# SBUF placement of the convolution input tiles and of the attention probability tiles, with an explicit slot list for the latter

A Trainium2 kernel in Tile, reviewed for correctness before it was run.

## The reference

~~~python
import math
import jax, jax.numpy as jnp
from jax import lax
import numpy as np
D_MODEL = 1024
BATCH = 1
SEQ = 2048
DEPTH = 1
DEC_BATCH = 1
DEC_SEQ = 256
PAST_LEN = 128
MIX_WIDTH = D_MODEL
MLA_HEADS = 8
QK_NOPE_DIM = 64
QK_ROPE_DIM = 32
V_HEAD_DIM = 64
Q_LORA_RANK = 256
KV_LORA_RANK = 128
KV_A_DIM = KV_LORA_RANK + QK_ROPE_DIM
QK_HEAD_DIM = QK_NOPE_DIM + QK_ROPE_DIM
MLA_WIDTH = MLA_HEADS * V_HEAD_DIM
ROPE_THETA = 10000.0
Q_BLOCK = 128
SSD_HEADS = 8
SSD_HEAD_DIM = 64
SSD_WIDTH = SSD_HEADS * SSD_HEAD_DIM
SSD_GROUPS = 2
HEADS_PER_GROUP = SSD_HEADS // SSD_GROUPS
D_STATE = 128
D_CONV = 5
CHUNK = 128
CONV_DIM = SSD_WIDTH + 2 * SSD_GROUPS * D_STATE
D_IN_PROJ = Q_LORA_RANK + KV_A_DIM + SSD_WIDTH + CONV_DIM + 2 * SSD_HEADS
IN_SPLITS = [Q_LORA_RANK,
             Q_LORA_RANK + KV_A_DIM,
             Q_LORA_RANK + KV_A_DIM + SSD_WIDTH,
             Q_LORA_RANK + KV_A_DIM + SSD_WIDTH + CONV_DIM]
D_FF = -(-8 * D_MODEL // (3 * 256)) * 256
EPS = 1e-6
kernel_name = 'hymba_mla_ssd_bidir_encoder'
def rms_norm(x, g):
    xf = x.astype(jnp.float32)
    y = xf * lax.rsqrt(jnp.mean(xf * xf, axis=-1, keepdims=True) + EPS)
    return (y * g.astype(jnp.float32)).astype(x.dtype)
def rope_tables(seq):
    pos = jnp.arange(seq, dtype=jnp.float32)
    inv = ROPE_THETA ** (-jnp.arange(0, QK_ROPE_DIM, 2, dtype=jnp.float32) / QK_ROPE_DIM)
    ang = pos[:, None] * inv[None, :]
    return jnp.cos(ang), jnp.sin(ang)
def apply_rope(x, cos, sin):
    x1, x2 = jnp.split(x.astype(jnp.float32), 2, axis=-1)
    c = cos[None, :, None, :]
    s = sin[None, :, None, :]
    return jnp.concatenate([x1 * c - x2 * s, x1 * s + x2 * c], axis=-1).astype(x.dtype)
def mla_mixer(q_lat, kv_lat, q_a_norm_g, w_q_b, kv_a_norm_g, w_kv_b):
    b, s, _ = q_lat.shape
    q = (rms_norm(q_lat, q_a_norm_g) @ w_q_b).reshape(b, s, MLA_HEADS, QK_HEAD_DIM)
    q_nope, q_rope = jnp.split(q, [QK_NOPE_DIM], axis=-1)
    c_kv, k_rope = jnp.split(kv_lat, [KV_LORA_RANK], axis=-1)
    kv = (rms_norm(c_kv, kv_a_norm_g) @ w_kv_b).reshape(b, s, MLA_HEADS, QK_NOPE_DIM + V_HEAD_DIM)
    k_nope, v = jnp.split(kv, [QK_NOPE_DIM], axis=-1)
    cos, sin = rope_tables(s)
    q_rope = apply_rope(q_rope, cos, sin)
    k_rope = apply_rope(k_rope[:, :, None, :], cos, sin)[:, :, 0, :]
    scale = QK_HEAD_DIM ** -0.5
    nb = s // Q_BLOCK
    def to_blocks(t):
        return t.reshape(b, nb, Q_BLOCK, *t.shape[2:]).swapaxes(0, 1)
    def attend(blk):
        qn, qr = blk
        logits = (jnp.einsum('bqhd,bkhd->bhqk', qn, k_nope, preferred_element_type=jnp.float32)
                  + jnp.einsum('bqhr,bkr->bhqk', qr, k_rope, preferred_element_type=jnp.float32)) * scale
        p = jax.nn.softmax(logits, axis=-1).astype(v.dtype)
        return jnp.einsum('bhqk,bkhd->bqhd', p, v)
    o = lax.map(attend, (to_blocks(q_nope), to_blocks(q_rope)))
    return o.swapaxes(0, 1).reshape(b, s, MLA_WIDTH)
def decay_matrix(a_cs):
    L = a_cs.shape[-1]
    diff = a_cs[..., :, None] - a_cs[..., None, :]
    mask = jnp.tril(jnp.ones((L, L), dtype=bool))
    return jnp.exp(jnp.where(mask, diff, -jnp.inf))
def ssd_scan(x, dt, a, bmat, cmat):
    bsz, l, h, p = x.shape
    n = bmat.shape[-1]
    c = l // CHUNK
    xdt = (x * dt[..., None]).reshape(bsz, c, CHUNK, h, p)
    a_cs = jnp.cumsum((dt * a).reshape(bsz, c, CHUNK, h).transpose(0, 1, 3, 2), axis=-1)
    bc = bmat.reshape(bsz, c, CHUNK, h, n)
    cc = cmat.reshape(bsz, c, CHUNK, h, n)
    scores = jnp.einsum('bclhn,bcshn->bchls', cc, bc) * decay_matrix(a_cs)
    y_diag = jnp.einsum('bchls,bcshp->bclhp', scores, xdt)
    decay_to_end = jnp.exp(a_cs[..., -1:] - a_cs).transpose(0, 1, 3, 2)[..., None]
    chunk_states = jnp.einsum('bclhn,bclhp->bchpn', bc * decay_to_end, xdt)
    chunk_decay = jnp.exp(a_cs[..., -1])
    def step(state, inp):
        st, dec = inp
        return state * dec[..., None, None] + st, state
    init = jnp.zeros((bsz, h, p, n), jnp.float32)
    _, states_in = lax.scan(step, init, (chunk_states.swapaxes(0, 1), chunk_decay.swapaxes(0, 1)))
    states_in = states_in.swapaxes(0, 1)
    decay_from_start = jnp.exp(a_cs).transpose(0, 1, 3, 2)[..., None]
    y_off = jnp.einsum('bclhn,bchpn->bclhp', cc * decay_from_start, states_in)
    return (y_diag + y_off).reshape(bsz, l, h, p)
def ssd_mixer(z, xbc, dt_raw, conv_w, conv_b, dt_bias, a_log, d_skip, ssd_norm_g):
    b, s, _ = xbc.shape
    pad = D_CONV // 2
    xbc = lax.conv_general_dilated(xbc, conv_w[:, None, :], window_strides=(1,),
                                   padding=[(pad, pad)], dimension_numbers=('NWC', 'WIO', 'NWC'),
                                   feature_group_count=CONV_DIM) + conv_b
    xbc = jax.nn.silu(xbc.astype(jnp.float32))
    xs, bm, cm = jnp.split(xbc, [SSD_WIDTH, SSD_WIDTH + SSD_GROUPS * D_STATE], axis=-1)
    xs = xs.reshape(b, s, SSD_HEADS, SSD_HEAD_DIM)
    bm = jnp.repeat(bm.reshape(b, s, SSD_GROUPS, D_STATE), HEADS_PER_GROUP, axis=2)
    cm = jnp.repeat(cm.reshape(b, s, SSD_GROUPS, D_STATE), HEADS_PER_GROUP, axis=2)
    dt = jax.nn.softplus(dt_raw.astype(jnp.float32).reshape(b, s, 2, SSD_HEADS)
                         + dt_bias.astype(jnp.float32))
    a = -jnp.exp(a_log.astype(jnp.float32))
    y_fwd = ssd_scan(xs, dt[:, :, 0], a[0], bm, cm)
    flip = lambda t: t[:, ::-1]
    y_bwd = flip(ssd_scan(flip(xs), flip(dt[:, :, 1]), a[1], flip(bm), flip(cm)))
    y = y_fwd + y_bwd + xs * d_skip.astype(jnp.float32)[:, None]
    y = y.reshape(b, s, SSD_WIDTH) * jax.nn.silu(z.astype(jnp.float32))
    return rms_norm(y, ssd_norm_g).astype(z.dtype)
def encoder_layer(x, attn_norm_g, w_in, q_a_norm_g, w_q_b, kv_a_norm_g, w_kv_b,
                  conv_w, conv_b, dt_bias, a_log, d_skip, ssd_norm_g, attn_out_norm_g,
                  w_out, ffn_norm_g, w_gate, w_up, w_down):
    h = rms_norm(x, attn_norm_g)
    q_lat, kv_lat, z, xbc, dt_raw = jnp.split(h @ w_in, IN_SPLITS, axis=-1)
    mla_out = rms_norm(mla_mixer(q_lat, kv_lat, q_a_norm_g, w_q_b, kv_a_norm_g, w_kv_b),
                       attn_out_norm_g)
    ssd_out = ssd_mixer(z, xbc, dt_raw, conv_w, conv_b, dt_bias, a_log, d_skip, ssd_norm_g)
    x = x + jnp.concatenate([mla_out, ssd_out.astype(mla_out.dtype)], axis=-1) @ w_out
    h = rms_norm(x, ffn_norm_g)
    return x + (jax.nn.silu(h @ w_gate) * (h @ w_up)) @ w_down
def encoder_trunk(x, layer_params, final_norm_g):
    for l in range(DEPTH):
        x = encoder_layer(x, *[p[l] for p in layer_params])
    return rms_norm(x, final_norm_g)
def setup_inputs(seed: int = 0) -> dict:
    key = jax.random.key(seed)
    ks = jax.random.split(key, 24)
    f32 = jnp.float32
    def dense(k, fan_in, fan_out):
        return jax.random.normal(k, (DEPTH, fan_in, fan_out), f32) * fan_in ** -0.5
    def gain(k, n):
        return 1.0 + 0.01 * jax.random.normal(k, (DEPTH, n), f32)
    dt0 = jnp.exp(jax.random.uniform(ks[10], (DEPTH, 2, SSD_HEADS), f32,
                                     math.log(1e-3), math.log(1e-1)))
    return {
        'x_prompt': jax.random.normal(ks[0], (BATCH, SEQ, D_MODEL), f32),
        'x_sample': jax.random.normal(ks[1], (DEC_BATCH, DEC_SEQ, D_MODEL), f32),
        'attn_norm_g': gain(ks[2], D_MODEL),
        'w_in': dense(ks[3], D_MODEL, D_IN_PROJ),
        'q_a_norm_g': gain(ks[4], Q_LORA_RANK),
        'w_q_b': dense(ks[5], Q_LORA_RANK, MLA_HEADS * QK_HEAD_DIM),
        'kv_a_norm_g': gain(ks[6], KV_LORA_RANK),
        'w_kv_b': dense(ks[7], KV_LORA_RANK, MLA_HEADS * (QK_NOPE_DIM + V_HEAD_DIM)),
        'conv_w': jax.random.normal(ks[8], (DEPTH, D_CONV, CONV_DIM), f32) * D_CONV ** -0.5,
        'conv_b': 0.01 * jax.random.normal(ks[9], (DEPTH, CONV_DIM), f32),
        'dt_bias': dt0 + jnp.log(-jnp.expm1(-dt0)),
        'a_log': jnp.log(jax.random.uniform(ks[11], (DEPTH, 2, SSD_HEADS), f32, 1.0, 16.0)),
        'd_skip': gain(ks[12], SSD_HEADS),
        'ssd_norm_g': gain(ks[13], SSD_WIDTH),
        'attn_out_norm_g': gain(ks[14], MLA_WIDTH),
        'w_out': dense(ks[15], MIX_WIDTH, D_MODEL),
        'ffn_norm_g': gain(ks[16], D_MODEL),
        'w_gate': dense(ks[17], D_MODEL, D_FF),
        'w_up': dense(ks[18], D_MODEL, D_FF),
        'w_down': dense(ks[19], D_FF, D_MODEL),
        'final_norm_g': 1.0 + 0.01 * jax.random.normal(ks[20], (D_MODEL,), f32),
    }
def reference(x_prompt, x_sample, attn_norm_g, w_in, q_a_norm_g, w_q_b, kv_a_norm_g, w_kv_b,
              conv_w, conv_b, dt_bias, a_log, d_skip, ssd_norm_g, attn_out_norm_g, w_out,
              ffn_norm_g, w_gate, w_up, w_down, final_norm_g):
    layer_params = (attn_norm_g, w_in, q_a_norm_g, w_q_b, kv_a_norm_g, w_kv_b,
                    conv_w, conv_b, dt_bias, a_log, d_skip, ssd_norm_g, attn_out_norm_g,
                    w_out, ffn_norm_g, w_gate, w_up, w_down)
    y_prompt = encoder_trunk(x_prompt, layer_params, final_norm_g)
    y_sample = encoder_trunk(x_sample, layer_params, final_norm_g)
    return (y_prompt, y_sample)
_first_inputs = setup_inputs
def setup_inputs(seed=0):
    import zlib
    import numpy as np
    out = dict(_first_inputs(seed))
    spreads = {}
    factors = {'attn_norm_g': 4.678,
     'q_a_norm_g': 8.0,
     'kv_a_norm_g': 5.274,
     'conv_b': 22.922,
     'd_skip': 64.0,
     'ssd_norm_g': 47.099,
     'attn_out_norm_g': 48.713,
     'ffn_norm_g': 32.574,
     'final_norm_g': 34.662}
    for name, (base, spread) in spreads.items():
        noise = np.random.default_rng([zlib.crc32(name.encode()), seed]).standard_normal(out[name].shape)
        drawn = base * np.exp(spread * noise) if base else spread * noise
        out[name] = __import__('jax').numpy.asarray(drawn.astype(out[name].dtype))
    for name, factor in factors.items():
        out[name] = (out[name] * factor).astype(out[name].dtype)
    return out
_narrow_inputs = setup_inputs
def setup_inputs(seed=0):
    out = dict(_narrow_inputs(seed))
    wider = {'d_skip': 12.0,
     'ssd_norm_g': 6.65,
     'attn_out_norm_g': 6.67,
     'ffn_norm_g': 4.53,
     'final_norm_g': 6.62}
    for name, times in wider.items():
        mean = out[name].mean()
        out[name] = (mean + times * (out[name] - mean)).astype(out[name].dtype)
    return out
_drawn_inputs = setup_inputs
def setup_inputs(seed=0):
    import zlib
    import numpy as np
    out = dict(_drawn_inputs(seed))
    spreads = {}
    factors = {'d_skip': 8.0}
    for name, (base, spread) in spreads.items():
        noise = np.random.default_rng([zlib.crc32(name.encode()), seed]).standard_normal(out[name].shape)
        drawn = base * np.exp(spread * noise) if base else spread * noise
        out[name] = __import__('jax').numpy.asarray(drawn.astype(out[name].dtype))
    for name, factor in factors.items():
        out[name] = (out[name] * factor).astype(out[name].dtype)
    return out
~~~

## The kernel before

This version passed the check below.

Parts that the change does not touch are left out, as marked.

~~~python
import math
from collections import deque
from contextlib import ExitStack
import numpy as np
import concourse.bass as bass
import concourse.tile as tile
from concourse import mybir
from concourse._compat import with_exitstack
F32 = mybir.dt.float32
F32R = mybir.dt.float32r
I32 = mybir.dt.int32
AF = mybir.ActivationFunctionType
ALU = mybir.AluOpType
AX = mybir.AxisListType
PSUM = bass.MemoryType.PSUM
DRAM = bass.MemoryType.DRAM
P = 128
D = 1024
KD = D // P
NH = 8
NOPE, ROPE, VD = 64, 32, 64
QKD = NOPE + ROPE
QL, KVL = 256, 128
SH, SP, NG, NST = 8, 64, 2, 128
SW = SH * SP
NTAP = 5
CONVD = SW + 2 * NG * NST
FF = 2816
NF = FF // P
EPS = 1e-6
WA = QL + KVL + ROPE + 2 * SH
SCALE = QKD ** -0.5
MAGIC = float(0x5F3759DF)
GRID = 1.5 * 2.0 ** 11
@with_exitstack
def hymba_kernel(ctx: ExitStack, tc: tile.TileContext, io, seqs, dbg=None):
    nc = tc.nc
    T = sum(x.shape[0] for x, _ in seqs)
    NT = T // P
    tile_src, tile_dst, tile_pos, seq_tiles = [], [], [], []
    for x, y in seqs:
        first = len(tile_src)
        n = x.shape[0] // P
        seq_tiles.append((first, n))
        for i in range(n):
            tile_src.append(x[i * P:(i + 1) * P, :])
            tile_dst.append(y[i * P:(i + 1) * P, :])
            tile_pos.append(i)
    def blocks(size):
        out = []
        for first, n in seq_tiles:
            for i in range(0, n, size):
                out.append((first + i, min(size, n - i)))
        return out
    def falling(size):
        return sorted(blocks(size), key=lambda b: ([b[0] < a + n for a, n in seq_tiles].index(True), -b[0]))
    base = ctx.enter_context(tc.tile_pool(name="base", bufs=1))
    mixer = ExitStack()
    const = mixer.enter_context(tc.tile_pool(name="const", bufs=1))
    dram = ctx.enter_context(tc.tile_pool(name="dram", bufs=1, space=DRAM))
    later = []
    def cload(name, shape, src, pool=const, now=False):
        t = pool.tile(shape, F32, name=name)
        later.append(lambda: nc.sync.dma_start(t, src))
        if now:
            later.pop()()
        return t
    ident = cload("ident", [P, P], io["c_mats"][:, 0, :], base, True)
# ... lines 69 to 78 left out
    dtall = const.tile([P, NT, 16], F32, name="dtall")
    d_hT = {t0: dram.tile([P, 2, KD, nt * P], F32, name=f"d_hT{t0}") for t0, nt in blocks(2)}
    d_q = [dram.tile([QKD, 2, T], F32, name=f"d_q{h}") for h in range(NH)]
    d_k = [dram.tile([P, 2, T], F32, name=f"d_k{p}") for p in range(NH // 2)]
    d_kr = dram.tile([ROPE, 2, T], F32, name="d_kr")
    d_v = dram.tile([T, NH, P], F32, name="d_v")
    d_z, d_y, d_C, d_sb = ([dram.tile([P, SW if m != "C" else NG * P], F32, name=f"d_{m}{i}") for i in range(NT)] for m in ("z", "y", "C", "sb"))
    d_cum = dram.tile([3, 2 * NT, SH * (SH + 1) * P], F32, name="d_cum")
    d_off = dram.tile([4, 2 * NT, SH, P], F32, name="d_off")
    d_x2 = [dram.tile([P, D], F32, name=f"d_x2{i}") for i in range(NT)]
    def f(t):
        return t.bitcast(F32)
    def pool(stack, name, bufs, **kw):
        return stack.enter_context(tc.tile_pool(name=name, bufs=bufs, reuse_waits="tile", **kw))
# ... lines 93 to 111 left out
    def rsqrt(pool, ss, n, width, name):
        ms = pool.tile([P, n], F32, name="rs_ms", tag="rs_ms")
        y = pool.tile([P, n], F32, name="rs_y", tag="rs_y")
        u = pool.tile([P, n], F32, name="rs_u", tag="rs_u")
# ... lines 116 to 124 left out
    def bank(tag):
        if tag in cycles:
            cycles[tag].append(cycles[tag].pop(0))
            tag = cycles[tag][-1]
        return banks.tile([P, 512], F32, name=f"bank_{tag}", tag=tag, bufs={"ma": 2, "mb": 2, "ta": 2, "tb": 1, "o": 1}[tag])
    hpool = ExitStack()
    hp = pool(hpool, "h", 2, side="right")
    with ExitStack() as ph:
# ... lines 133 to 135 left out
        wa = wp.tile([P, 2, KD, 448], F32R, name="wa")[..., :WA]
        wz = wp.tile([P, 2, KD, SW], F32R, name="wz")
        wq = wp2.tile([P, 2, 2, NH * QKD], F32R, name="wq")
        wk = wp2.tile([P, 2, 2, NH * NOPE], F32R, name="wk")
        n_w = [0]
        def load_w(dst_hi, dst_lo, src, n):
            raw = sb.tile([P, 2, 512], F32, name="raw", tag="kq", bufs=5)
# ... lines 143 to 145 left out
        def x_rows(t0, nt, room=None):
            ss = sb.tile([P, nt], F32, name="ss", tag="ss")
            xs = []
            for i in range(nt):
                xt = sb.tile([P, D], F32, name="xt", tag="xt", bufs=4) if room is None else room[:, i, :]
                nc.sync.dma_start(xt, tile_src[t0 + i])
                xs.append(xt)
                junk = sb.tile([P, D], F32, name="junk", tag="junk", bufs=1)
                nc.scalar.activation(junk, xt, AF.Square, accum_out=ss[:, i:i + 1])
# ... lines 155 to 165 left out
        def new_hT(nt):
            return [hp.tile([P, 2, KD, 256], F32R, name="hT", tag="hT") for _ in range(nt // 2)]
        def rope(src, nh, pos, name):
            cs = sb.tile([P, 2, 16], F32, name="cs", tag="cs", bufs=3)
            nc.sync.dma_start(cs, io["c_rope"][pos * P:(pos + 1) * P])
            v = src.rearrange("p h (t r) -> p h t r", t=2)
            a = sb.tile([P, nh, 2, 16], F32, name=f"rope_a{nh}", bufs=1)
            b = sb.tile([P, nh, 2, 16], F32, name=f"rope_b{nh}", bufs=1)
# ... lines 174 to 179 left out
        def latent(t0, i, hT, ssl):
# ... lines 181 to 184 left out
            lat = sb.tile([P, WA], F32, name="lat", tag="lat", bufs=4)
            nc.scalar.activation(lat, ps[:, :WA], AF.Copy)
            junk2 = sb.tile([P, QL], F32, name="junk2", tag="junk2", bufs=1)
# ... lines 188 to 192 left out
        def gate(t0, i, hT):
# ... lines 194 to 197 left out
            z = sb.tile([P, SW], F32, name="z", tag="z")
            nc.scalar.activation(z, ps, AF.Silu)
            nc.sync.dma_start(d_z[t0 + i], z)
        def latent_turn(t0, nt, lats, ssl):
# ... lines 202 to 207 left out
            lT = sb.tile([P, 2, 3, 512], F32R, name="lT", tag="lT", bufs=1)
# ... lines 209 to 216 left out
            krs = sb.tile([P, 2, 512], F32R, name="kq", tag="kq", bufs=5)[:ROPE]
# ... lines 218 to 220 left out
        def keys(t0, nt, lT, p):
# ... lines 222 to 225 left out
            ks = sb.tile([P, 2, 512], F32R, name="kq", tag="kq", bufs=5)
            split_ps(ks[:, 0, :n], ks[:, 1, :n], ps[:, :n])
            nc.sync.dma_start(d_k[p][:, :, t0 * P:t0 * P + n], f(ks)[:, :, :n])
        def vals(t0, i, lT):
# ... lines 230 to 232 left out
            vs = sb.tile([P, NH, 2, VD], F32R, name="vs", tag="vs")
# ... lines 234 to 236 left out
        def queries(t0, i, lT, qs):
            c = slice(i * P, (i + 1) * P)
            q = sb.tile([P, NH, QKD], F32, name="q", tag="q", bufs=4)
# ... lines 240 to 247 left out
        def query_turn(t0, nt, qs, h):
# ... lines 249 to 252 left out
            qst = sb.tile([P, 2, 512], F32R, name="kq", tag="kq", bufs=5)[:QKD]
# ... lines 254 to 265 left out
        with tc.manual_schedule(engines={mybir.EngineType.DVE}):
            room = sb.tile([P, 3, D], F32, name="room", tag="lT", bufs=1) if bl[0][1] < 4 else None
# ... lines 268 to 273 left out
        for job in later:
            job()
        todo = deque()
        for b, (t0, nt) in enumerate(bl):
            n = nt * P
# ... lines 279 to 281 left out
            ssl = sb.tile([P, 2, nt], F32, name="ssl", tag="ssl")
            lats = []
            for i in range(nt):
                lats.append(latent(t0, i, hT, ssl))
                for _ in range(4 if i else 0):
                    if todo:
                        todo.popleft()()
            while todo:
                todo.popleft()()
            if nxt:
                for j, t in enumerate(hT):
                    nc.sync.dma_start(d_hT[t0 + 2 * j], f(t))
                xs = x_rows(*nxt)
            gates = deque(lambda i=i: gate(t0, i, hT) for i in range(nt))
            for i in range(nt // 2 if b else nt):
                gates.popleft()()
            lT = latent_turn(t0, nt, lats, ssl)
            qs = {}
# ... lines 300 to 302 left out
            if nxt:
                while gates:
                    gates.popleft()()
                hT = new_hT(nxt[1])
                turns = [lambda k=k: x_turn(xs, nxt[1], hT, k) for k in range(KD)]
            else:
                turns = []
                work[nt + 2:nt + 2] = gates
            for i, job in enumerate(work):
                job()
                if i < len(turns):
                    turns[i]()
            for job in turns[len(work):]:
                job()
            todo.extend(lambda h=h, t0=t0, nt=nt, qs=qs: query_turn(t0, nt, qs, h) for h in range(NH))
        while todo:
            todo.popleft()()
    dpool = pool(mixer, "decays", 1)
    dfs, dtd, dec, dts, coarse, fine, off = (dpool.tile([P, 2, NT, SH], F32, name=m) for m in ("dfs", "dtd", "dec", "dts", "coarse", "fine", "off"))
    dsplit = dpool.tile([P, 2, NT, SH], F32, name="dsplit")
    with ExitStack() as ph:
        wp0 = pool(ph, "b_w0", 1)
        st = pool(ph, "b_st", 2)
        wp = pool(ph, "b_w", 1)
        wx = [(wp if j else wp0).tile([P, 2, KD, P], F32R, name=f"wx{j}") for j in range(4)]
        with ExitStack() as inner:
            sb = pool(inner, "t_sb", 1)
            def tmp(name):
                return sb.tile([P, NT, 16], F32, name=name)
            def bc(row):
                return row.rearrange("p (o h) -> p o h", o=1).to_broadcast([P, NT, 16])
            av = sb.tile([P, 16], F32, name="av")
            nc.scalar.activation(av, alog, AF.Exp)
            nc.vector.tensor_scalar(av, av, -1.0, None, op0=ALU.mult)
            u, e, s, s2, w = (tmp(f"sp{i}") for i in range(5))
            nc.vector.tensor_tensor(u, dtall, bc(dtb), op=ALU.add)
            nc.vector.tensor_scalar(e, u, -1.0, None, op0=ALU.mult)
            nc.vector.tensor_tensor(e, e, u, op=ALU.min)
            nc.scalar.activation(e, e, AF.Exp)
            nc.vector.tensor_scalar(s, e, 2.0, None, op0=ALU.add)
            nc.vector.reciprocal(s, s)
            nc.vector.tensor_tensor(s, s, e, op=ALU.mult)
            nc.vector.tensor_tensor(s2, s, s, op=ALU.mult)
            nc.vector.tensor_scalar(w, s2, 2.0 / 17, None, op0=ALU.mult)
            for c in (15, 13, 11, 9, 7, 5, 3):
                nc.vector.scalar_tensor_tensor(w, w, 2.0 / c, s2, op0=ALU.add, op1=ALU.mult)
            nc.vector.scalar_tensor_tensor(w, w, 2.0, s, op0=ALU.add, op1=ALU.mult)
            nc.vector.scalar_tensor_tensor(u, u, 0.0, w, op0=ALU.max, op1=ALU.add)
            da = e
            nc.vector.tensor_tensor(da, u, bc(av), op=ALU.mult)
            for d in range(2):
                nc.vector.tensor_copy(dts[:, d], u[:, :, d * SH:(d + 1) * SH])
                nc.vector.tensor_copy(dsplit[:, d], da[:, :, d * SH:(d + 1) * SH])
            nc.vector.tensor_scalar(coarse, dsplit, GRID, None, op0=ALU.add)
            nc.vector.tensor_scalar(coarse, coarse, -GRID, None, op0=ALU.add)
            nc.vector.tensor_tensor(fine, dsplit, coarse, op=ALU.subtract)
            nc.vector.tensor_scalar(off, dts, 1e-37, None, op0=ALU.max)
            nc.scalar.activation(off, off, AF.Ln)
        wp2 = pool(ph, "b_w2", 1)
        wx += [wp2.tile([P, 2, KD, P], F32R, name=f"wx{j}") for j in range(4, KD)]
        mp = pool(ph, "b_m", 1)
        sb = pool(ph, "b_sb", 2)
        BT = 2
        bl = blocks(BT)
        n = BT * P
        starts = {a for a, _ in seq_tiles}
        X, Y, H = {}, {}, {}
        def load_h(b):
            t0, nt = bl[b]
            H[b] = hp.tile([P, 2, KD, n], F32R, name="hT", tag="hT")
            nc.sync.dma_start(f(H[b]), d_hT[t0])
        H.update(enumerate(hT))
        for j in range(KD):
            raw = st.tile([P, KD, P], F32, name="rawx", tag="rawx")
            nc.sync.dma_start(raw, io["w_x"][:, j])
            c = slice(j * P, (j + 1) * P)
            split_w(wx[j][:, 0], wx[j][:, 1], raw, "pool" if j % 2 else "act")
        def proj(b, j):
            if j == 0:
                X[b] = sb.tile([P, KD, n + 4], F32, name="X", tag="X", bufs=3)
            ps = bank("ma").rearrange("p (j n) -> p j n", j=2)
            for jj in range(2):
                c = slice((j + jj) * P, (j + jj + 1) * P)
                for k in range(KD):
                    mm3(ps[:, jj, :], wx[j + jj][:, 0, k, :], wx[j + jj][:, 1, k, :], H[b][:, 0, k, :], H[b][:, 1, k, :], k == 0, k == KD - 1)
            nc.scalar.activation(X[b][:, j:j + 2, 2:n + 2], ps, AF.Copy)
        def last(b):
            return b + 1 == len(bl) or bl[b + 1][0] in starts
        def halo(b, j):
            c = slice(j, j + 2)
            if bl[b][0] in starts:
                nc.gpsimd.memset(X[b][:, c, 0:2], 0.0)
            else:
                nc.scalar.activation(X[b][:, c, 0:2], X[b - 1][:, c, n:n + 2], AF.Copy)
                nc.scalar.activation(X[b - 1][:, c, n + 2:n + 4], X[b][:, c, 2:4], AF.Copy)
            if last(b):
                nc.gpsimd.memset(X[b][:, c, n + 2:n + 4], 0.0)
        def conv(b, j):
            t0, nt = bl[b]
            if j == 0:
                Y[b] = sb.tile([P, KD, n], F32, name="Y", tag="Y")
            x, y = X[b], Y[b]
            for j in (j, j + 1):
                nc.scalar.activation(y[:, j, :], x[:, j, 0:n], AF.Identity, bias=cb[:, j:j + 1], scale=cw[:, j, 0:1])
                for t in range(1, NTAP):
                    nc.vector.scalar_tensor_tensor(y[:, j, :], x[:, j, t:t + n], cw[:, j, t:t + 1], y[:, j, :], op0=ALU.mult, op1=ALU.add)
            if j == KD - 1:
                nc.scalar.activation(y, y, AF.Silu)
                for i in range(nt):
                    nc.sync.dma_start(d_C[t0 + i].rearrange("p (g t) -> p g t", g=NG), y[:, 6:8, i * P:(i + 1) * P])
        state = {"s": None}
        def hb(a, d, c):
            return a[:, d, c, :].rearrange("p (h o) -> p h o", o=1).to_broadcast([P, SH, SP])
        fix = {}
        identr = mp.tile([P, P], F32R, name="identr")
        nc.vector.tensor_copy(identr, ident)
        never = mp.tile([P, 2, P], F32R, name="never")
        for d, m in enumerate((m_gt, m_lt)):
            nc.vector.tensor_scalar(never[:, d], m, -2.0 ** 100, None, op0=ALU.mult)
        for d in range(2):
            r = mp.tile([P, SH, P], F32R, name=f"rows{d}")
            o = mp.tile([P, P], F32R, name=f"offs{d}")
            raw = sb.tile([P, SH + 1, P], F32, name="rk", tag="Y")
            nc.sync.dma_start(raw, io["c_rk"].rearrange("k (h l) -> k h l", l=P))
            nc.vector.tensor_copy(o, raw[:, 0])
            nc.vector.tensor_copy(r, raw[:, 1:])
            fix[d] = r, o
        def load_rows(c):
            for d in range(2):
                r, o = fix[d]
                for q in range(3):
                    at = (0, 8, 32)[q]
                    nc.sync.dma_start(f(r)[at:at + SH], d_cum[q, d * NT + c, :SH * SH * P].rearrange("(h x l) -> h x l", h=SH, l=P))
                for q in range(4):
                    at = (16, 24, 40, 48)[q]
                    nc.sync.dma_start(f(o)[at:at + SH], d_off[q, d * NT + c])
        def decays(c, even):
            w = []
            for d in range(2):
                r, o = fix[d]
                if d:
                    e = sb.tile([P, SH, P], F32, name="e1", tag="e1", bufs=1)
                elif even:
                    e = sb.tile([P, SH, P], F32, name="e0", tag="e0", bufs=2)
                else:
                    e = st.tile([P, SH, P], F32, name="e0", tag="rawx")
                for hh in range(2):
# ... lines 450 to 453 left out
                    nc.scalar.activation(e[:, s, :], pd, AF.Exp)
                w.append(e)
            nc.vector.tensor_tensor(w[0], w[0], w[1], op=ALU.add)
            return w[0]
        def cum_rows():
            d_diag = d_cum.rearrange("q (t r) (h x) -> q (r h) t x", t=3, h=SH)[..., :P]
            for src, qc, qo in ((coarse, (0, 1), (0, 1)), (fine, (2,), ()), (off, (), (2, 3))):
# ... lines 461 to 464 left out
                part = sb.tile([96, 2, 3, P], F32R, name="part", tag="Y")
# ... lines 466 to 473 left out
        def turn(c, y):
# ... lines 475 to 477 left out
            xs = sb.tile([P, SW], F32, name="xs", tag="xs")
# ... lines 479 to 483 left out
            bt = sb.tile([P, SW], F32, name="bt", tag="bt")
            nc.scalar.activation(bt, ps, AF.Copy)
            xv = xs.rearrange("p (h d) -> p h d", h=SH)
            yo = sb.tile([P, SH, SP], F32, name="yo", tag="yo")
            nc.gpsimd.tensor_tensor(yo, xv, dskip.rearrange("p (h o) -> p h o", o=1).to_broadcast([P, SH, SP]), op=ALU.mult)
            xd = []
            for d in range(2):
                t = sb.tile([P, SH, SP], F32, name=f"xd{d}", tag=f"xd{d}", bufs=1)
                nc.gpsimd.tensor_tensor(t, xv, hb(dtd, d, c), op=ALU.mult)
                xd.append(t.rearrange("p h d -> p (h d)"))
            return xs, bt, yo, xd
        def scan(c, y, w, xs, bt, yo, xd):
# ... lines 496 to 501 left out
            if old is not None:
# ... lines 503 to 506 left out
                to = mp.tile([P, SH, SP], F32, name="to", tag="to")
                nc.vector.tensor_tensor(to, po.rearrange("p (h d) -> p h d", h=SH), hb(dfs, 0, c), op=ALU.mult)
                nc.gpsimd.tensor_tensor(yo, yo, to, op=ALU.add)
            for d in range(2):
# ... lines 511 to 514 left out
                ns = sb.tile([P, SW], F32, name=f"ns{d}", tag=f"ns{d}")
# ... lines 516 to 545 left out
        for b in range(nb + 2):
            parts = {}
            if 0 <= b - 2 < nb:
                t0, nt = bl[b - 2]
                ys = [Y[b - 2][:, :, i * P:(i + 1) * P] for i in range(nt)]
            else:
                nt, ys = 0, []
            if b + 1 < nb and b + 1 not in H:
                load_h(b + 1)
            for u in range(4):
                if b < nb:
                    proj(b, 2 * u)
                    halo(b, 2 * u)
                    if b and not last(b - 1):
                        conv(b - 1, 2 * u)
                    if last(b):
                        conv(b, 2 * u)
                i, part = divmod(u, 2)
                if i < nt:
                    if part == 0:
                        parts[i] = (decay[t0 + i],) + turn(t0 + i, ys[i])
                    else:
                        scan(t0 + i, ys[i], *parts.pop(i))
                if part and 0 <= b - 1 < nb:
                    c = bl[b - 1][0] + i
                    decay[c] = decays(c, b % 2 == 0)
                    if c + 1 < NT:
                        load_rows(c + 1)
            if b == 0:
                decay_sums()
    hpool.close()
    op = pool(ctx, "e_o", 4, side="right")
    mpool = pool(mixer, "mla", 1)
    mla = {}
    for t0, nt in blocks(4):
        t = mpool.tile([P, nt, SW], F32, name=f"mla{t0}")
        mla.update({t0 + i: t[:, i:i + 1, :] for i in range(nt)})
        mla[t0, nt] = t
    HF = NF // 2
    d_B = {m: dram.tile([P, HF, 512], F32, name=f"d_B{m}") for m in (4, 5, 6, 7)}
    def block_sums():
        for j in range(HF):
            top, low = (op.tile([P, D], F32, name="o", tag="o") for _ in range(2))
            nc.sync.dma_start(top, io["w_down"][j])
            nc.sync.dma_start(low, io["w_down"][j + HF])
            yield
            b11, b12, b21, b22 = top[:, :512], top[:, 512:], low[:, :512], low[:, 512:]
            for m, out, x, y in ((5, b11, b12, b11), (7, b12, b22, b12), (6, b22, b22, b11), (4, b21, b21, b22)):
                nc.gpsimd.tensor_tensor(out, x, y, op=ALU.subtract)
                yield
                nc.sync.dma_start(d_B[m][:, j], out)
    with ExitStack() as ph:
        kvs = [pool(ph, "c_kv0", 1)]
        qp = pool(ph, "c_q", 2)
        lp = pool(ph, "c_l", 2)
        sb = pool(ph, "c_sb", 2)
        kvs.append(pool(ph, "c_kv1", 1))
        turn, prod, late, held, tail, count = deque(), deque(), deque(), deque(), deque(), [0]
        LAG = 4
        def step(hold=False):
            more = bool(turn)
            if turn:
                held.append(turn.popleft()())
                if not hold:
                    release()
            while len(prod) > LAG or (prod and not more):
                prod.popleft()()
                if not more:
                    break
            if late and late[0][0] <= count[0]:
                late.popleft()[1]()
            count[0] += 1
        def release():
            while held:
                held.popleft()()
        def load_head(h):
            kv = kvs[h % 2]
            k = kv.tile([QKD, 2, T], F32R, name="k", tag="k")
            nc.sync.dma_start(f(k)[:NOPE], d_k[h // 2][(h % 2) * NOPE:(h % 2 + 1) * NOPE])
            nc.sync.dma_start(f(k)[NOPE:], d_kr)
            v = kv.tile([P, NT, P], F32R, name="v", tag="v")
            nc.sync.dma_start(f(v), d_v[:, h, :].rearrange("(t p) d -> p t d", p=P))
            return k, v
        def block(h, k, v, t0, nt, s0, sn):
            n = nt * P
            first = count[0] == 0
            chunks = [(a, min(4, sn - a)) for a in range(0, sn, 4)]
            nch = len(chunks)
            q = qp.tile([QKD, 2, 512], F32R, name="q", tag="q")
            nc.sync.dma_start(f(q)[:, :, :n], d_q[h][:, :, t0 * P:t0 * P + n])
            rs = sb.tile([P, 4, nch], F32, name="rs", tag="rs", bufs=4)
            pr = {}
            def score(i, j, mx):
                a, m = chunks[j]
                c = slice(i * P, (i + 1) * P)
                if first and i % 2 and j < 3:
                    ps = bank("t")
                else:
                    ps = bank("m")
                kk = slice((s0 + a) * P, (s0 + a + m) * P)
                mm3(ps[:, :m * P], q[:, 0, c], q[:, 1, c], k[:, 0, kk], k[:, 1, kk], True, True)
                nc.vector.tensor_reduce(mx[:, j:j + 1], ps[:, :m * P], axis=AX.X, op=ALU.max, negate=nch == 1)
                return ps
            def weight(i, j, ps, bias):
                m = chunks[j][1]
                if sn > 2:
                    e = sb.tile([P, 512], F32, name="pr", tag="pr", bufs=20)
                else:
                    e = sb.tile([P, 256], F32, name="pr1", tag="pr1", bufs=2)
                nc.scalar.activation(e[:, :m * P], ps[:, :m * P], AF.Exp, bias=bias, accum_out=rs[:, i, j:j + 1])
                pr[i, j] = e
            for i in range(nt):
                mx = sb.tile([P, 5], F32, name="mx", tag="mx", bufs=4)
                pss = []
                for j in range(nch):
                    pss.append(score(i, j, mx))
                    if j == min(1, nch - 1):
                        release()
                        while tail:
                            tail.popleft()()
                    if 2 <= j < nch - 1 or j == 2 == nch - 1:
                        step()
                if nch == 1:
                    step()
                    weight(i, 0, pss[0], mx[:, 0:1])
                    step()
                    continue
                nc.vector.tensor_reduce(mx[:, nch:nch + 1], mx[:, :nch], axis=AX.X, op=ALU.max, negate=True)
                bias = mx[:, nch:nch + 1]
                for j in range(nch - 1):
                    if j < 2:
                        step()
                    weight(i, j, pss[j], bias)
                tail.append(lambda i=i, ps=pss[-1], bias=bias: weight(i, nch - 1, ps, bias))
                step(hold=True)
            po = [None]
            def turned(kt):
                ps = bank("t")
                for i in range(nt):
                    nc.tensor.transpose(ps[:, i * P:(i + 1) * P], pr[i, kt // 4][:, kt % 4 * P:(kt % 4 + 1) * P], ident)
                pT = lp.tile([P, 2, 512], F32R, name="pT", tag="pT", bufs=6)
                prod.append(lambda: product(kt, pT))
                return lambda: split_ps(pT[:, 0, :n], pT[:, 1, :n], ps[:, :n])
            def product(kt, pT):
                if kt == 0:
                    po[0] = bank("o")
                nc.tensor.matmul(po[0][:, :n], v[:, s0 + kt, :], pT[:, 0, :n], start=kt == 0, stop=False)
                nc.tensor.matmul(po[0][:, :n], v[:, s0 + kt, :], pT[:, 1, :n], start=False, stop=kt == sn - 1)
                if kt == sn - 1:
                    finish()
            def finish():
                ot = lp.tile([P, 512], F32, name="ot", tag="ot")
                nc.scalar.activation(ot[:, :n], po[0][:, :n], AF.Copy)
                late.append((count[0] + 2, lambda: turned_back(ot)))
            def turned_back(ot):
                ri = sb.tile([P, 4, 1], F32, name="ri", tag="ri")
                if nch > 1:
                    nc.vector.tensor_reduce(ri[:, :nt], rs[:, :nt], axis=AX.X, op=ALU.add)
                    nc.vector.reciprocal(ri[:, :nt], ri[:, :nt])
                else:
                    nc.vector.reciprocal(ri[:, :nt], rs[:, :nt])
                ps = bank("t").rearrange("p (i t d) -> p i t d", i=4, t=2)
                for i in range(nt):
                    nc.tensor.transpose(ps[:, i], ot[:, i * P:(i + 1) * P], ident)
                lo = sb.tile([P, 4, VD], F32, name="lo", tag="lo", bufs=1)
                nc.scalar.activation(lo[:, :nt], ps[:, :nt, 1, :], AF.Copy)
                nc.vector.tensor_tensor(lo[:, :nt], ps[:, :nt, 0, :], lo[:, :nt], op=ALU.add)
                nc.gpsimd.tensor_tensor(mla[t0, nt][:, :, h * VD:(h + 1) * VD], lo[:, :nt], ri[:, :nt].to_broadcast([P, nt, VD]), op=ALU.mult)
            for kt in range(sn):
                turn.append(lambda kt=kt: turned(kt))
        work = [(h, s0 + o, min(4, sn - o), s0, sn) for h in range(NH) for s0, sn in seq_tiles for o in range(0, sn, 4)]
        heads = {}
        def next_block():
            h, *rest = work.pop(0)
            if h not in heads:
                heads[h] = load_head(h)
            block(h, *heads[h], *rest)
        next_block()
        sums = block_sums()
        with tc.manual_schedule(engines={mybir.EngineType.PE, mybir.EngineType.Activation, mybir.EngineType.DVE, mybir.EngineType.Pool}):
            while work:
                next_block()
                for _ in range(2):
                    next(sums, None)
            for _ in sums:
                pass
            while tail:
                tail.popleft()()
            while turn or prod or late:
                step()
    G = 3
    W = G * P
    assert NT % (2 * G) == 0
    order = [c for c, _ in falling(1)]
    parts = [(order[i:i + G], order[i + G:i + 2 * G]) for i in range(0, NT, 2 * G)]
    hbs = [pool(ctx, "e_hb0", 1, side="right")]
    H, first_xs = {}, {}
    def columns_of(s, half, xs):
        h = hbs[half].tile([P, KD, W], F32, name=f"hB{half}", tag="hB")
# ... lines 745 to 750 left out
    with ExitStack() as ph:
# ... lines 752 to 754 left out
        wo = [wp.tile([P, 2, D], F32R, name=f"wo{k}") for k in range(KD)]
        def load_wo(k):
            raw = op.tile([P, D], F32, name="o", tag="o")
            nc.sync.dma_start(raw, io["w_out"][:, k, :])
            split_w(wo[k][:, 0], wo[k][:, 1], raw, "pool" if k % 2 else "act")
        grow = wp.tile([P, D], F32, name="grow")
# ... lines 761 to 767 left out
        def gather(c):
            y = sb.tile([P, SW], F32, name="y2", tag="y2", bufs=4)
            z = sb.tile([P, SW], F32, name="z2", tag="z2")
            sc = sb.tile([P, SW], F32, name="sc", tag="sc", bufs=3)
# ... lines 772 to 774 left out
            if c not in ends:
                ct = sb.tile([P, NG, P], F32, name="ct", tag="ct")
                nc.sync.dma_start(ct, d_C[c].rearrange("p (g t) -> p g t", g=NG))
                old = bst["s"]
                ns = sb.tile([P, SW], F32, name="nsb", tag="nsb")
# ... lines 780 to 786 left out
                to = sb.tile([P, SW], F32, name="to2", tag="to2")
# ... lines 788 to 792 left out
            ss = sb.tile([P, 2], F32, name="ss2", tag="ss2")
            junk = sb.tile([P, SW], F32, name="junk3", tag="to2")
# ... lines 795 to 800 left out
        def turned(c, y):
            mT = mp.tile([P, 2, KD, P], F32R, name="mT", tag="mT", bufs=3)
# ... lines 803 to 808 left out
        def project(c, mT):
            xt = mp.tile([P, D], F32, name="xr", tag="xr")
# ... lines 811 to 818 left out
            if c in order[:2 * G]:
                xn = op.tile([P, D], F32, name="o", tag="o")
                ss = sb.tile([P, 1], F32, name="ss5", tag="ss5")
# ... lines 822 to 825 left out
            if c == order[G]:
                columns_of(0, 0, [first_xs.pop(t) for t in order[:G]])
        ys, mTs = {}, {}
        WO = {2: range(KD)}
        for i in range(NT + 3):
# ... lines 831 to 834 left out
            if 0 <= i - 2 < NT:
                mTs[i - 2] = turned(order[i - 2], ys.pop(i - 2))
            if 0 <= i - 3 < NT:
                project(order[i - 3], mTs.pop(i - 3))
    mixer.close()
    HK = KD // 2
    hbs.append(pool(ctx, "e_hb1", 1, side="right"))
    MS = (1, 2, 6, 5, 3, 7, 4)
    d_A = {(m, s): dram.tile([P, HF, G, P], F32, name=f"d_A{m}_{s}") for m in MS for s in range(len(parts))}
    with ExitStack() as ph:
# ... lines 845 to 851 left out
        def normed(tiles):
            xs = []
            for c in tiles:
                if c in first_xs:
                    xs.append(first_xs.pop(c))
                    continue
                xt = op.tile([P, D], F32, name="o", tag="o")
                nc.sync.dma_start(xt, d_x2[c])
                ss = sb.tile([P, 3], F32, name="ss3", tag="ss3")
                for half in range(2):
                    junk = tp.tile([P, 512], F32, name="junk4", tag="S1")
# ... lines 863 to 865 left out
                nc.vector.tensor_scalar(xt, xt, r[:, 0:1], None, op0=ALU.mult)
                xs.append(xt)
            return xs
        def turned(s, half):
# ... lines 870 to 873 left out
        U = {}
        def tokens(s, m):
# ... lines 876 to 895 left out
            U[s, m] = (u1 if m == 1 else up).tile([P, 2, HK, W], F32R, name=f"U{m}", tag=f"U{m}")
            split(U[s, m], src)
        raws, ws = {}, {}
        def weights(s, j, m, u):
            if m == 1:
                raw = rp.tile([P, 2, KD, P], F32, name="rawf", tag="rawf")
# ... lines 902 to 907 left out
            elif m == 2:
                src = a12
                s1 = tp.tile([P, HK, P], F32, name="S1", tag="S1")
# ... lines 911 to 925 left out
            w = wp.tile([P, 2, HK, P], F32R, name="ws", tag="ws")
            split(w, src)
            ws[s, j, m, u] = w
        def product(ps, s, j, m, u, more):
            w, x = ws.pop((s, j, m, u)), U[s, m]
            for k in range(HK):
                for n, (a, b) in enumerate(((0, 0), (0, 1), (1, 0))):
                    nc.tensor.matmul(ps[:, :W], w[:, a, k, :], x[:, b, k, :], start=k + n == 0 and not more, stop=k == HK - 1 and n == 2, skip_group_check=more)
        X, Z, V, C = {}, {}, {}, {}
        def new(name, bufs=1):
            return gp.tile([P, W], F32, name=name, tag=name, bufs=bufs)
        def taken(name, u, ps):
            C[name, u] = new(f"{name}{u}", 1 + u)
            nc.scalar.activation(C[name, u], ps[:, :W], AF.Copy)
# ... lines 940 to 948 left out
        def group(s, j, m, u):
            if m == 1:
                X[u] = bank(("ma", "mb")[u])
                product(X[u], s, j, m, u, False)
                taken("c11", u, X[u])
            elif m == 2:
                Z[u] = bank(("tb", "o")[u])
                product(Z[u], s, j, m, u, False)
                closed("c11", u, Z[u])
            elif m == 6:
                product(X[u], s, j, m, u, True)
                taken("c21", u, X[u])
            elif m == 5:
                product(X[u], s, j, m, u, True)
                taken("c22", u, X[u])
            elif m == 3:
                product(X[u], s, j, m, u, True)
# ... lines 966 to 988 left out
        AHEAD = 7
# ... lines 990 to 1007 left out
    with ExitStack() as ph:
        rp = pool(ph, "f_raw", 4)
        ap = pool(ph, "f_a", 2)
        pool(ph, "f_pad", 1).tile([P, 16], F32, name="pad")
# ... lines 1012 to 1015 left out
        gf = gp.tile([P, D], F32, name="gf")
        nc.sync.dma_start(gf, io["final_norm_g"].to_broadcast([P, D]))
        acc = {}
        B = {1: (0, 0), 2: (1, 0), 3: (1, 1)}
        def columns(m, j):
            raw = rp.tile([P, 512], F32, name="rawd", tag="rawd")
# ... lines 1022 to 1026 left out
            w = wp.tile([P, 2, 512], F32R, name="wd", tag="wd")
# ... lines 1028 to 1031 left out
        def operand(m, s, t):
            raw = ap.tile([P, HF, P], F32, name="rawa", tag="rawa")
            nc.sync.dma_start(raw, d_A[m, s][:, :, t])
            n_a[0] += 1
            a = hbs[n_a[0] % 2].tile([P, 2, HF, P], F32R, name="as", tag="hB")
# ... lines 1037 to 1039 left out
        def finish(c, y):
            junk = gp.tile([P, D], F32, name="junk5", tag="junk5")
            sst = sb.tile([P, 1], F32, name="sst", tag="sst")
# ... lines 1043 to 1048 left out
        L, R = slice(0, 512), slice(512, 1024)
        AHEAD = 5
# ... lines 1051 to 1053 left out
        def prepare(m, upto):
            while len(cols[m]) < upto:
                cols[m].append(columns(m, len(cols[m])))
        prepare(1, AHEAD)
        ahead = operand(*work[0])
        for i, (m, s, t) in enumerate(work):
# ... lines 1060 to 1069 left out
            if m == 1:
                for c in (lo[t], hi[t]):
                    acc[c] = cp.tile([P, D], F32, name=f"acc{c}", tag=f"acc{c}")
# ... lines 1073 to 1082 left out
            elif m == 3:
                add(y0[:, R], ps, y0[:, R])
                for c in (hi[t], lo[t]):
                    xt = op.tile([P, D], F32, name="o", tag="o")
# ... lines 1087 to 1094 left out
def layout(inputs):
# ... lines 1096 to 1130 left out
    rk[:16, :P] = rk[32:40, :P] = 1.0
    for q, at in enumerate((16, 24, 40, 48)):
        rk[at:at + SH, P:] = np.repeat(np.eye(SH), P, axis=1) * (1.0 if q > 1 else -1.0)
    out["c_rk"] = rk
    out["c_zero"] = np.zeros((6 * (a["x_prompt"].shape[1] + a["x_sample"].shape[1]) // P, SH * (SH + 1) * P), np.float32)
    out["c_rope"] = np.stack([np.cos(ang), np.sin(ang)], axis=1).astype(np.float32)
    return {n: np.ascontiguousarray(v) for n, v in out.items()}
def build(arrays, dbg=None):
    import concourse.bacc as bacc
    nc = bacc.Bacc("TRN2", target_bir_lowering=False, num_devices=1)
    aps = {n: nc.dram_tensor(n, v.shape, mybir.dt.from_np(v.dtype), kind="ExternalInput").ap() for n, v in arrays.items()}
    outs = [nc.dram_tensor(f"y{i}", arrays[f"x{i}"].shape, F32, kind="ExternalOutput").ap() for i in range(2)]
# ... lines 1143 to 1152 left out
~~~

## The change

The convolution input tiles `X` move out of the shared `b_sb` pool into a pool of their own, `b_x`, placed directly after the projection weights. In attention, the twenty rotating `pr` buffers become twenty single-buffer tags spread over two pools, `c_p0` and `c_p1`. A `free` deque hands the tags out and takes them back once a chunk has been transposed. The probability tiles then lie over memory that the previous phase gives up early, so attention can start sooner with the same total SBUF.

~~~diff
--- before.py
+++ after.py
@@ -359,8 +359,9 @@
             nc.vector.tensor_scalar(off, dts, 1e-37, None, op0=ALU.max)
             nc.scalar.activation(off, off, AF.Ln)
         wp2 = pool(ph, "b_w2", 1)
         wx += [wp2.tile([P, 2, KD, P], F32R, name=f"wx{j}") for j in range(4, KD)]
+        xp = pool(ph, "b_x", 3)
         mp = pool(ph, "b_m", 1)
         sb = pool(ph, "b_sb", 2)
         BT = 2
         bl = blocks(BT)
@@ -378,9 +379,9 @@
             c = slice(j * P, (j + 1) * P)
             split_w(wx[j][:, 0], wx[j][:, 1], raw, "pool" if j % 2 else "act")
         def proj(b, j):
             if j == 0:
-                X[b] = sb.tile([P, KD, n + 4], F32, name="X", tag="X", bufs=3)
+                X[b] = xp.tile([P, KD, n + 4], F32, name="X", tag="X")
             ps = bank("ma").rearrange("p (j n) -> p j n", j=2)
             for jj in range(2):
                 c = slice((j + jj) * P, (j + jj + 1) * P)
                 for k in range(KD):
@@ -596,8 +597,10 @@
                 nc.sync.dma_start(d_B[m][:, j], out)
     with ExitStack() as ph:
         kvs = [pool(ph, "c_kv0", 1)]
         qp = pool(ph, "c_q", 2)
+        pr0, pr1 = pool(ph, "c_p0", 1), pool(ph, "c_p1", 1)
+        free = deque((pr0 if i < 12 else pr1, f"pr{i}") for i in range(20))
         lp = pool(ph, "c_l", 2)
         sb = pool(ph, "c_sb", 2)
         kvs.append(pool(ph, "c_kv1", 1))
         turn, prod, late, held, tail, count = deque(), deque(), deque(), deque(), deque(), [0]
@@ -633,9 +636,9 @@
             nch = len(chunks)
             q = qp.tile([QKD, 2, 512], F32R, name="q", tag="q")
             nc.sync.dma_start(f(q)[:, :, :n], d_q[h][:, :, t0 * P:t0 * P + n])
             rs = sb.tile([P, 4, nch], F32, name="rs", tag="rs", bufs=4)
-            pr = {}
+            pr, taken = {}, {}
             def score(i, j, mx):
                 a, m = chunks[j]
                 c = slice(i * P, (i + 1) * P)
                 if first and i % 2 and j < 3:
@@ -648,9 +651,11 @@
                 return ps
             def weight(i, j, ps, bias):
                 m = chunks[j][1]
                 if sn > 2:
-                    e = sb.tile([P, 512], F32, name="pr", tag="pr", bufs=20)
+                    at = free.popleft()
+                    e = at[0].tile([P, 512], F32, name="pr", tag=at[1])
+                    taken.setdefault(j, []).append(at)
                 else:
                     e = sb.tile([P, 256], F32, name="pr1", tag="pr1", bufs=2)
                 nc.scalar.activation(e[:, :m * P], ps[:, :m * P], AF.Exp, bias=bias, accum_out=rs[:, i, j:j + 1])
                 pr[i, j] = e
@@ -682,8 +687,10 @@
             def turned(kt):
                 ps = bank("t")
                 for i in range(nt):
                     nc.tensor.transpose(ps[:, i * P:(i + 1) * P], pr[i, kt // 4][:, kt % 4 * P:(kt % 4 + 1) * P], ident)
+                if kt % 4 == 3:
+                    free.extend(taken.pop(kt // 4, ()))
                 pT = lp.tile([P, 2, 512], F32R, name="pT", tag="pT", bufs=6)
                 prod.append(lambda: product(kt, pT))
                 return lambda: split_ps(pT[:, 0, :n], pT[:, 1, :n], ps[:, :n])
             def product(kt, pT):
~~~

## The check

The check is the build for the chip, then a run in the instruction-level simulator with its race detector on. The run must end, and the outputs must be finite and agree with the reference within bounds. The ways it can end:

A. it passes
B. a data race: two accesses to the same memory (SBUF, PSUM or DRAM) that nothing orders, a PSUM bank conflict among them
C. a semaphore race: a wait that different increments can meet, or an increment or clear that is not ordered with a wait and can change what the wait sees
D. deadlock or hang: instructions wait on each other for ever, whether the build finds the cycle, the simulator stops, or the run times out
E. NaN or inf turns up in an output or on the way
F. wrong values: finite, but they differ from the reference by more than the check allows
G. a read of memory that was never written or still holds another tile's data, or an access out of bounds
H. the build refuses the kernel: no space, an operand or instruction that the hardware rules do not allow, or a check of the builder such as low-precision accumulation
I. the chip stops the program with an error

## The review, before the run

The arithmetic is untouched. The risks are the new slot list, the ordering it implies, and the layout of the pools.

**Slot list, counted.** The sequences are 16 and 2 tiles. A prompt block has `nt = 4` and `nch = 4`, so it takes 16 slots, and its last `weight(3, 3)` sits in `tail` until the next block. Fifteen are therefore taken when a block's code ends, leaving 5 free.

In the next prompt block each `i` does the following:
- It drains `tail` (4 left) and steps once at `j == 2`.
- It steps and takes (3), steps and takes (2), then takes (1).
- It runs `step(hold=True)`.

That is four steps per `i`. The fourth executes `turned(4i + 3)`, and `free.extend(taken.pop(kt // 4, ()))` returns four slots, giving 5 again. The minimum is 1, so `free.popleft()` never meets an empty deque.

**Sample block.** `sn = 2` takes the `pr1` branch in `sb` and uses no listed slot. It drains `tail` at `j == 0` (5 to 4) and makes four steps, kt 0 to 3, so `free` becomes 8. The next head's first block then swings between 5 and 9. In its last `i` it runs the two sample turns and two steps with no turn left, and ends at 5. The cycle closes for every head, and placing the sample first gives the same cycle.

**Reuse too early.** A slot returns only after all four `kt` of its chunk have emitted `nc.tensor.transpose(... pr[i, kt // 4] ...)` for every `i`. These are the only readers of a `pr` tile. For chunk 3, `weight(3, 3)` has run from `tail` before kt 12. `taken` is local to each block, and the tail lambda closes over its own block's `weight`, so slots are credited to the right block. Tile still orders the new ACT write after the PE reads, because both tiles share a single-buffer tag. The list only chooses a tag.

**Chunk ends.** The slots come back at `kt % 4 == 3`. With `sn = 16` every chunk is full, so nothing leaks. A full chunk also writes all 512 columns of its tile.

**Deadlock.** Inside `manual_schedule` PE, ACT, DVE and Pool keep program order. Each slot handed out had its last reader emitted earlier, so program order satisfies every dependence. Block 0 is outside the manual region. Its weights may now be reordered among themselves, since they no longer share a tag. They all have distinct slots, so none can take another's place. Deferred splits in `held` delay the `t` banks exactly as before and do not hold `pr` tiles.

**X tiles.** `pool(ph, "b_x", 3)` gives tag `X` the same three buffers. `halo` still needs only `X[b]` and `X[b - 1]`, and `conv` lags by at most one block. The visible code has no other user of tag `X` in `sb`.

**Space.** `X` is 8 × 260 × 4 = 8320 bytes, a multiple of 32, and three of them make 24960 either way. Twelve plus eight `pr` tiles of 2048 bytes equal the former twenty. Stack peaks in both phases are unchanged apart from possible pool alignment. Tag `pr1` exists both in `c_p0` and in `c_sb`, but tags belong to their pool.

**Across phases.** The 24 KiB of `c_p0` fall roughly on `b_x`, and `c_p1` on what follows it. All these pools use `reuse_waits="tile"` through the same helper, as the passing version did. The first `Exp` into such a tile waits for the older tiles in its bytes. Those are finished by phase B alone, so no cycle arises.

**Names.** `taken` in `block` is local, and the later `def taken` is a different scope. `xp` and `free` collide with nothing visible.

**Numerics.** Same instructions, shapes and `accum_out` columns, so values do not change.

The place that deserves the least trust is the reuse of phase B memory by the two new pools, because the waits there come from the framework and not from a line of this code. The margin of one free slot comes next, but it holds on every trip.

Chances: A 91%, B 1.5%, C 0.5%, D 2.5%, E 0.5%, F 0.5%, G 1%, H 2%, I 0.5%.

Forecast: A

## The result

The version passed the check.

## An earlier try

An earlier version of this change deadlocked:

~~~text
DeadlockException: Deadlock detected!
Tile k_9762 (needed by I-9763, InstDMACopy from kernel.py::627) is waiting for a slot of tag 'k' (without tag= or offset=, a tile's tag is its name) of pool 'c_kv0' (bufs=1); all of that tag's slots are held by k_7412.
Tile v_9765 (needed by I-9766, InstDMACopy from kernel.py::630) is waiting for a slot of tag 'v' (without tag= or offset=, a tile's tag is its name) of pool 'c_kv0' (bufs=1); all of that tag's slots are held by v_7415.
Tile k_11030 (needed by I-11031, InstDMACopy from kernel.py::627) is waiting for a slot of tag 'k' (without tag= or offset=, a tile's tag is its name) of pool 'c_kv1' (bufs=1); all of that tag's slots are held by k_8494.
Tile v_11033 (needed by I-11034, InstDMACopy from kernel.py::630) is waiting for a slot of tag 'v' (without tag= or offset=, a tile's tag is its name) of pool 'c_kv1' (bufs=1); all of that tag's slots are held by v_8497.
Tile q_8426 (needed by I-8427, InstDMACopy from kernel.py::638) is waiting for a slot of tag 'q' (without tag= or offset=, a tile's tag is its name) of pool 'c_q' (bufs=2); all of that tag's slots are held by q_7819, q_8121.
[cut]
~~~

From that version to this one:

~~~diff
--- before.py
+++ after.py
@@ -592,20 +592,20 @@
             yield
             b11, b12, b21, b22 = top[:, :512], top[:, 512:], low[:, :512], low[:, 512:]
             for m, out, x, y in ((5, b11, b12, b11), (7, b12, b22, b12), (6, b22, b22, b11), (4, b21, b21, b22)):
                 nc.gpsimd.tensor_tensor(out, x, y, op=ALU.subtract)
                 yield
                 nc.sync.dma_start(d_B[m][:, j], out)
     with ExitStack() as ph:
         kvs = [pool(ph, "c_kv0", 1)]
         qp = pool(ph, "c_q", 2)
-        prs = [pool(ph, "c_p0", 12), pool(ph, "c_p1", 8)]
-        n_pr = [0]
+        pr0, pr1 = pool(ph, "c_p0", 1), pool(ph, "c_p1", 1)
+        free = deque((pr0 if i < 12 else pr1, f"pr{i}") for i in range(20))
         lp = pool(ph, "c_l", 2)
         sb = pool(ph, "c_sb", 2)
         kvs.append(pool(ph, "c_kv1", 1))
         turn, prod, late, held, tail, count = deque(), deque(), deque(), deque(), deque(), [0]
         LAG = 4
         def step(hold=False):
             more = bool(turn)
             if turn:
                 held.append(turn.popleft()())
@@ -631,35 +631,36 @@
             return k, v
         def block(h, k, v, t0, nt, s0, sn):
             n = nt * P
             first = count[0] == 0
             chunks = [(a, min(4, sn - a)) for a in range(0, sn, 4)]
             nch = len(chunks)
             q = qp.tile([QKD, 2, 512], F32R, name="q", tag="q")
             nc.sync.dma_start(f(q)[:, :, :n], d_q[h][:, :, t0 * P:t0 * P + n])
             rs = sb.tile([P, 4, nch], F32, name="rs", tag="rs", bufs=4)
-            pr = {}
+            pr, taken = {}, {}
             def score(i, j, mx):
                 a, m = chunks[j]
                 c = slice(i * P, (i + 1) * P)
                 if first and i % 2 and j < 3:
                     ps = bank("t")
                 else:
                     ps = bank("m")
                 kk = slice((s0 + a) * P, (s0 + a + m) * P)
                 mm3(ps[:, :m * P], q[:, 0, c], q[:, 1, c], k[:, 0, kk], k[:, 1, kk], True, True)
                 nc.vector.tensor_reduce(mx[:, j:j + 1], ps[:, :m * P], axis=AX.X, op=ALU.max, negate=nch == 1)
                 return ps
             def weight(i, j, ps, bias):
                 m = chunks[j][1]
                 if sn > 2:
-                    e = prs[n_pr[0] % 20 >= 12].tile([P, 512], F32, name="pr", tag="pr")
-                    n_pr[0] += 1
+                    at = free.popleft()
+                    e = at[0].tile([P, 512], F32, name="pr", tag=at[1])
+                    taken.setdefault(j, []).append(at)
                 else:
                     e = sb.tile([P, 256], F32, name="pr1", tag="pr1", bufs=2)
                 nc.scalar.activation(e[:, :m * P], ps[:, :m * P], AF.Exp, bias=bias, accum_out=rs[:, i, j:j + 1])
                 pr[i, j] = e
             for i in range(nt):
                 mx = sb.tile([P, 5], F32, name="mx", tag="mx", bufs=4)
                 pss = []
                 for j in range(nch):
                     pss.append(score(i, j, mx))
@@ -681,18 +682,20 @@
                         step()
                     weight(i, j, pss[j], bias)
                 tail.append(lambda i=i, ps=pss[-1], bias=bias: weight(i, nch - 1, ps, bias))
                 step(hold=True)
             po = [None]
             def turned(kt):
                 ps = bank("t")
                 for i in range(nt):
                     nc.tensor.transpose(ps[:, i * P:(i + 1) * P], pr[i, kt // 4][:, kt % 4 * P:(kt % 4 + 1) * P], ident)
+                if kt % 4 == 3:
+                    free.extend(taken.pop(kt // 4, ()))
                 pT = lp.tile([P, 2, 512], F32R, name="pT", tag="pT", bufs=6)
                 prod.append(lambda: product(kt, pT))
                 return lambda: split_ps(pT[:, 0, :n], pT[:, 1, :n], ps[:, :n])
             def product(kt, pT):
                 if kt == 0:
                     po[0] = bank("o")
                 nc.tensor.matmul(po[0][:, :n], v[:, s0 + kt, :], pT[:, 0, :n], start=kt == 0, stop=False)
                 nc.tensor.matmul(po[0][:, :n], v[:, s0 + kt, :], pT[:, 1, :n], start=False, stop=kt == sn - 1)
                 if kt == sn - 1:
~~~

## Which parts matter

Each of these was run through the same check:

- the change without its part at lines 382 to 382 (from `X[b] = sb.tile([P, KD, n + 4], F32, name="X", tag="X", bufs=3)`) of the kernel before: passed the check
- the change without its part at lines 652 to 652 (from `e = sb.tile([P, 512], F32, name="pr", tag="pr", bufs=20)`) of the kernel before: passed the check

## Why

**The slot list decides the result.** The earlier try differs from this version only in how an Exp gets its `pr` tile, and it deadlocked. It took `prs[n_pr[0] % 20 >= 12].tile([P, 512], F32, name="pr", tag="pr")`: pools of 12 and 8, chosen by a running number. The total was the same twenty tiles.

Tiles are taken row by row, `(0,0)`, `(0,1)`, and so on, but they end by column. `turned(4j+3)` is the last reader of chunk j in all four rows.

Count the earlier try over head 0. Call its prompt blocks b0, b1, b2 and number the tiles 0–15, 16–31, 32–47. Row 0 of b1 (16–19) lies in `c_p1`, rows 1 to 3 (20–31) in `c_p0`. Each finished chunk of b1 therefore frees three tiles in `c_p0` and only one in `c_p1`. All of 32–39 must go to `c_p1`.

By `weight(1, 2)` of b2, tile 38, chunks 0 and 1 of b1 can have gone. `c_p1` then holds 18, 19 and 32–37: eight of eight. `c_p0` has six slots idle.

The waiter, `weight(1, 2)`, stands in row 1 of b2. The next reader to free a `c_p1` slot is `turned(11)` of b1, which ends tile 18 and is emitted later, in row 2. PE cannot run ahead to it, because the scores of row 2 come first. If `bank("m")` cycles `ma` and `mb` (two buffers each; the definition is left out), `score(2, 2)` needs the bank that `weight(1, 2)` has yet to read. ACT and PE then wait on each other.

The printed message fits as a consequence. The `k`, `v` and `q` tiles it lists wait for heads and blocks that never finish. It is cut before any `pr` tile is named.

**Why this version holds.** `at = free.popleft()` can only hand out a tag that `free.extend(taken.pop(kt // 4, ()))` has already returned, or one never used. The return stands after the transposes of the chunk's last column. For its `pr` slot, every Exp thus waits only for instructions earlier in the code.

The supply is enough. A prompt block ends with five slots free. From the second prompt block of a head on, each row drains one `tail`, takes three more and gets four back, so the low point is one. The sample block's own Exps take none; it drains one `tail`, and its steps return four.

**What orders the data.** Each `pr{i}` tag has one buffer, so Tile makes the new Exp wait for the old tile's transposes. Returning a chunk at `kt % 4 == 0` would put its tags back in the list with readers still to be emitted, so that only the tags ahead of them in the deque would keep the next Exp behind those readers (not run). Shrinking the list by two would empty the deque at the low point of one and fail in Python (not run).

**X tiles.** `xp` has three buffers, as `bufs=3` gave in `sb`. `halo` reaches back to `X[b - 1]` and `conv` lags by at most one block.

**Each part alone.** The version with X left in `sb` passed. So did the version with `pr` left in `sb` with `bufs=20`: there any free slot serves any tile, and `taken.pop(kt // 4, ())` finds nothing to return. Neither part is needed for the other's correctness.

**Not settled.** No run shown tells whether attention starts earlier, exactly which older tiles the new pools overlie, or which instruction stopped first in the earlier try.

## On a chip

A pass here says nothing about the earlier start that the new placement is for; no timing is shown. The values of `Exp` may also differ slightly on a chip: the Trainium skill's page "ScalarE: Activation LUTs" gives a measured error of up to 165 ULP, and nothing shown says whether the simulator models it. The bank order is in substance the old one, so no new PSUM collision risk is visible in the code.

## The review in hindsight

The forecast was right. The step that decided it is "Each slot handed out had its last reader emitted earlier, so program order satisfies every dependence", backed by the count of free slots with its minimum of one. The earlier try breaks exactly that property, with the same number of tiles in total.

One sentence covers less than it seems to: "The list only chooses a tag." For data ordering it is true, since Tile makes the new write wait for the old reads. For progress, the choice of tag matters: the earlier try chose its pool by a running number and deadlocked, by the count above with six slots idle in the other pool. The review's deadlock paragraph does cover this, but it never says that a plain rotation over the two pools would fail.

The review ranked the phase overlap as the least trusted place and the one-slot margin second. The earlier try points to the order in which slots are handed out and given back as the sharper risk. The checks of the X tiles, the sample block and the space agree with the runs.

## What to carry to other kernels

When one tag with many buffers is split over several pools or tags, compare the order in which tiles are taken with the order in which they end. A single tag lets any freed slot serve; a fixed rotation over two pools can leave one full while the other has slots idle, and by the count above the earlier try deadlocked in that form. For each hand-out, find the last reader of the slot's old tile and check that it stands earlier in the code. Count free slots at the low point of each trip as well as the total.
